# A change to a kernel

A Trainium2 kernel in raw Bass. Each change is traced through the code before it is run; then its result is given, and at the end why.

## The inputs

From the reference program:

~~~python
D_MODEL = 1024
BATCH = 1
SEQ = 1024
DEPTH = 2
GRID_W = 64
CTX_LEN = 256
EPS = 1e-6
Q_BLOCK = 128
ROPE_THETA = 10000.0
F32 = jnp.float32
POOL_WINDOWS = (2, 4, 8, 16)
POOL_GROUP = D_MODEL // 8
POOL_WIDTH = POOL_GROUP * len(POOL_WINDOWS)
DIFF_HEADS = 4
DIFF_HEAD_DIM = 64
DIFF_V_DIM = 2 * DIFF_HEAD_DIM
DIFF_QK_WIDTH = DIFF_HEADS * 2 * DIFF_HEAD_DIM
DIFF_WIDTH = DIFF_HEADS * DIFF_V_DIM
AB_IN_WIDTH = POOL_WIDTH + 2 * DIFF_QK_WIDTH + DIFF_WIDTH
AB_OUT_WIDTH = POOL_WIDTH + DIFF_WIDTH
MLA_HEADS = 16
MLA_NOPE = 64
MLA_ROPE = 32
MLA_QK = MLA_NOPE + MLA_ROPE
MLA_V = 64
MLA_Q_RANK = 384
MLA_KV_RANK = 256
FFN_HIDDEN = -(-(8 * D_MODEL) // (3 * 256)) * 256
N_AB = (DEPTH + 1) // 2
N_MLA = DEPTH // 2
kernel_name = "hybrid_pool_diffattn_mla_prefix_dit"
~~~

The reference program's inputs, by name, type and shape:

~~~text
x: float32 [1, 1024, 1024]
c: float32 [1, 1024]
ctx: float32 [1, 256, 1024]
c_ctx: float32 [1024]
mod_w: float32 [2, 1024, 6144]
mod_b: float32 [2, 6144]
norm_mix_g: float32 [2, 1024]
norm_ffn_g: float32 [2, 1024]
ffn_w_gate: float32 [2, 1024, 2816]
ffn_w_up: float32 [2, 1024, 2816]
ffn_w_down: float32 [2, 2816, 1024]
ab_w_in: float32 [1, 1024, 2048]
ab_w_out: float32 [1, 1024, 1024]
pool_w: float32 [1, 4, 128, 128]
pool_scale: float32 [1, 512]
diff_q_norm_g: float32 [1, 64]
diff_k_norm_g: float32 [1, 64]
diff_lam_q1: float32 [1, 64]
diff_lam_k1: float32 [1, 64]
diff_lam_q2: float32 [1, 64]
diff_lam_k2: float32 [1, 64]
diff_subln_g: float32 [1, 128]
mla_w_dq: float32 [1, 1024, 384]
mla_q_lat_g: float32 [1, 384]
mla_w_uq: float32 [1, 384, 1536]
mla_w_dkv: float32 [1, 1024, 288]
mla_kv_lat_g: float32 [1, 256]
mla_w_ukv: float32 [1, 256, 2048]
mla_q_norm_g: float32 [1, 96]
mla_k_norm_g: float32 [1, 96]
mla_w_out: float32 [1, 1024, 1024]
~~~

## The kernel

This version passes the check below. Parts that the changes do not touch are left out, as marked.

~~~python
from contextlib import ExitStack
import numpy as np
import concourse.bass as bass
from concourse import mybir
F32 = mybir.dt.float32
F32R = mybir.dt.float32r
ALU = mybir.AluOpType
ACT = mybir.ActivationFunctionType
AX = mybir.AxisListType
D = 1024
KT = D // 128
LAT, CTX = 1024, 256
T = LAT + CTX
# ... lines 14 to 18 left out
HEADS1, NOPE, ROPE, VD1 = 16, 64, 32, 64
QK1 = NOPE + ROPE
# ... lines 21 to 26 left out
BANK = 512
CHUNKS = ((0, 512), (512, 512), (1024, 256))
RANGES = ((0, LAT, 0), (LAT, T, 1))
TT = T // 128
QT = LAT // 128
VEC = {}
def _vec_columns():
    at = 0
# ... lines 35 to 56 left out
class Env:
# ... lines 58 to 60 left out
    def sbuf(self, ctx):
        return lambda name, shape, dt: ctx.enter_context(self.nc.sbuf_tensor(name, shape, dt))
    def phase(self, ctx):
# ... lines 64 to 66 left out
        def sem(name):
            self.live.append(self.nc.alloc_semaphore(name=name))
            return self.live[-1]
# ... lines 70 to 94 left out
def free_at_start(eng, counts):
    for s, n in counts:
        eng.sem_inc(s, n)
def products(nc, out, pairs):
    n = 3 * len(pairs)
    at = 0
# ... lines 101 to 108 left out
def attention0(e, qs, ks, vs, P, p1, pt, o_sb, sq, tmp, ahi, alo):
    nc, S = e.nc, e.scratch
    N, PT, RING_P, SHARE = 10 * HEADS0, 6, 6, LAT // 2
    PAIR_COUNT, PERIODS = 5 * HEADS0, 10 * HEADS0 + 12
    first_unit = [sum(len(PAIRS0[y % 5]) for y in range(J)) for J in range(PAIR_COUNT + 1)]
    with ExitStack() as ctx:
        sb, sem = e.phase(ctx)
# ... lines 116 to 122 left out
        M0, CB, M1, TB, OB = 0, 2 * BANK, 2 * BANK + 2 * CTX, 5 * BANK, 7 * BANK
# ... lines 124 to 132 left out
        def unit(J, k):
# ... lines 134 to 164 left out
        with nc.Block() as block:
            @block.sync
            def _(sp):
                def values(h):
                    if h >= 2:
                        sp.wait_ge(s["pv"], 21 * (h - 1))
                    sp.dma_start(vs[:, h % 2, :, :].rearrange("p t v -> p (t v)"), S["v0"][h, :, :]).then_inc(s[f"v{h % 2}"], 16)
# ... lines 172 to 180 left out
            def _(pe):
                def arrived(h):
# ... lines 183 to 185 left out
                    else:
                        pe.wait_ge(s[f"qk{h % 2}"], 192 * ((h + h % 2) // 2))
# ... lines 188 to 229 left out
                def value(u):
# ... lines 231 to 241 left out
                    last.then_inc(s["pv"], 1)
# ... lines 243 to 276 left out
            def _(act):
                def exps(n, m):
                    h, q = divmod(n, 10)
                    a = 0 if q < 8 else LAT
                    if m == 0:
# ... lines 282 to 284 left out
                        src, dst = e.ps[:, M0 + a:M0 + T], P[:, n % RING_P, a:T]
                        total = s0[:, h % 2, q:q + 1]
                    else:
# ... lines 288 to 292 left out
                        src, dst = e.ps[:, M1 - CTX:M1 + LAT - a], p1[n % 2][:, 0:T - a]
                        total = s1[:, n % 2:n % 2 + 1]
                    nc.scalar.activation(dst, src, ACT.Exp, bias=nb[:, n % 4, m:m + 1], accum_out=total).then_inc(s[f"e{m}"], 1)
                def copy(x):
                    u = x[1]
                    act.wait_ge(s["turn"], turn_index[x] + 1)
                    if u >= PT:
                        act.wait_ge(s["pv"], u - PT + 1)
                    nc.scalar.activation(pt[:, u % PT, :], e.ps[:, tbank(x):tbank(x) + BANK], ACT.Copy).then_inc(s["copy"], 1)
                def copy_out(J):
                    h, p = divmod(J, 5)
                    act.wait_ge(s["pv"], first_unit[J + 1])
                    if h >= 2:
                        act.wait_ge(s["tmp"], 5 * (h - 2) + p + 1)
                    nc.scalar.activation(o_sb[:, h % 2, 256 * p:256 * p + 256], e.ps[:, OB:OB + 256], ACT.Copy).then_inc(s["out"], 1)
# ... lines 308 to 419 left out
            def _(pool):
                def combine(n):
# ... lines 422 to 427 left out
                    nc.gpsimd.tensor_tensor(P[:, slot, LAT:T], P[:, slot, LAT:T], p1[x][:, 0:CTX], ALU.add).then_inc(s["comb"], 1)
# ... lines 429 to 439 left out
def pool_mixer(e, ahi, alo, residual, x_dram):
# ... lines 441 to 444 left out
    with ExitStack() as ctx:
        sb, sem = e.phase(ctx)
# ... lines 447 to 451 left out
        s = {x: sem("pm_" + x) for x in ("zero", "weights", "sum", "d", "y", "hi", "lo", "x")}
        arrived = [sem(f"pm_in{g}") for g in range(G)]
        with nc.Block() as block:
# ... lines 455 to 467 left out
            def _(pool):
                for a, b in ((0, PAD), (PAD + LAT, 3 * PAD + LAT), (W - PAD, W)):
                    nc.gpsimd.memset(u[:, :, a:b], 0.0).then_inc(s["zero"], 1)
            def low(dve, g):
                for c, (a, w) in enumerate(CHUNKS):
                    dve.wait_ge(s["hi"], 3 * g + c + 1)
                    x = VEC["pool_scale"][0] + g
                    nc.vector.scalar_tensor_tensor(alo[:, g, a:a + w], e.ps[:, (g % 2) * 3 * BANK + a:(g % 2) * 3 * BANK + a + w],
                                                   e.vec[:, x:x + 1], ahi[:, g, a:a + w].bitcast(F32),
                                                   ALU.mult, ALU.subtract).then_inc(s["lo"], 1)
            @block.vector
            def _(dve):
                dve.wait_ge(s["zero"], 3)
                sums = 0
                for g, w in enumerate(WINDOWS):
# ... lines 483 to 487 left out
                    while m < w:
                        dst = (wa, wb)[m.bit_length() % 2]
# ... lines 490 to 512 left out
                dve.wait_ge(s["lo"], 3 * G)
            @block.tensor
            def _(pe):
                for g in range(G):
                    pe.wait_ge(s["d"], 2 * g + 2)
                    for c, (a, w) in enumerate(CHUNKS):
                        if g >= 2:
                            pe.wait_ge(s["lo"], 3 * (g - 2) + c + 1)
# ... lines 521 to 530 left out
def heads1(e, cqh, cql, ckh, ckl, krt, ssb, spare):
    nc, S = e.nc, e.scratch
    KQ, KK = Q_RANK // 128, KV_RANK // 128
    NQ = HEADS1 * QK1
    OUTS = 4
# ... lines 536 to 539 left out
        at, taken = taken, taken + n
# ... lines 541 to 547 left out
    at = (TT + 1) * ROPE
    krot = e.squares[:, at:at + TT * ROPE].rearrange("p (t f) -> p t f", f=ROPE)
    with ExitStack() as ctx:
        sb, sem = e.phase(ctx)
# ... lines 552 to 555 left out
        oh, ol = sb("h1_oh", [QK1, OUTS, BANK], F32R), sb("h1_ol", [QK1, OUTS, BANK], F32R)
        krb = ra[:, 0:TT, :]
        qg, kg = sb("h1_qgain", [QK1, 1], F32), sb("h1_kgain", [QK1, 1], F32)
        s = {x: sem("h1_" + x) for x in (
            "cons", "whi", "wlo", "tab", "pre", "sw", "rc", "prep", "unitq", "unitk", "unitv", "sqq", "sqk", "ssq", "ssk",
            "sdq", "sdk", "rq", "rk", "rkr", "qs", "ks", "ra", "qrot", "kr", "turn", "hi", "lo", "vhi", "vlo")}
        wfull = [sem(f"h1_wfull{x}") for x in range(7)]
        stored = [sem(f"h1_stored{x}") for x in range(OUTS)]
        vstored = [sem(f"h1_vstored{x}") for x in range(2)]
        QB, KB, VBANK, TB = 0, 3 * BANK, (5 * BANK, 2 * BANK), 6 * BANK
        WORDER = (("q", 0), ("k", 0), ("q", 1), ("k", 1), ("q", 2), ("k", 2), ("k", 3))
        def raw(x):
            kind, n = WORDER[x]
            rows = KQ if kind == "q" else KK
            return qn[:, x % 4, 0:rows * BANK].rearrange("p (k f) -> p k f", f=BANK)
# ... lines 571 to 573 left out
        def split_at(kind, n):
            return WORDER.index((kind, n)) + 1
        TURNS = 8 * 9
        def turn_number(t, u):
            n = 8 * t + u - 20
            return n if 0 <= n < TURNS else None
        def turn_source(n):
            return ("k" if n >= 64 or n // 8 % 2 else "q"), n // 16
        with nc.Block() as block:
            @block.sync
            def _(sp):
                sp.dma_start(tk, e.dram["rope_tab"]).then_inc(s["cons"], 16)
                sp.dma_start(gr, e.dram["rope_g"]).then_inc(s["cons"], 16)
                for x, (kind, n) in enumerate(WORDER):
                    if x >= 4:
                        sp.wait_ge(s["wlo"], x - 3)
                    src = e.dram["w_uq" if kind == "q" else "w_ukv"]
                    sp.dma_start(raw(x), src[n, :, :, :]).then_inc(wfull[x], 16)
                e.clear_old(sp)
                def store_turn(t, u):
                    n = turn_number(t, u)
                    if n is None:
                        return
                    which, g = turn_source(n)
                    dst = S[which + "1"]
                    sp.wait_ge(s["lo"], n + 1)
                    u8 = n % 8
                    for x, buf in enumerate((oh, ol)):
                        to = dst[4 * u8:4 * u8 + 4, :, 256 * g:256 * g + 256].rearrange("(h x) d t -> x d h t", x=2)
                        sp.dma_start(to[x, :, :, :], buf[:, n % OUTS, :].rearrange("p (h t) -> p h t", h=2).bitcast(F32))\
                          .then_inc(stored[n % OUTS], 16)
# ... lines 605 to 615 left out
                for x in range(OUTS):
                    sp.wait_ge(stored[x], 32 * (TURNS // OUTS))
                for x in range(2):
                    sp.wait_ge(vstored[x], 32 * TT)
            @block.gpsimd
            def _(pool):
                pool.wait_ge(s["cons"], 32)
                nc.gpsimd.tensor_scalar(gr[:, 0, :], gr[:, 0, :], QK1 ** -0.5, 1.0, ALU.mult, ALU.mult).then_inc(s["tab"], 1)
# ... lines 624 to 636 left out
                def rope_q(t):
                    x = qn[:, t % 4, :].rearrange("p (h d) -> p h d", d=QK1)
                    pool.wait_ge(s["qs"], 2 * t + 2)
                    if t:
                        pool.wait_ge(s["qrot"], t)
                    nc.gpsimd.tensor_tensor(ra, x[:, :, NOPE:QK1], wide(tq[:, t, 0:32]), ALU.mult).then_inc(s["ra"], 1)
# ... lines 643 to 647 left out
                    nc.gpsimd.tensor_tensor(x[:, :, NOPE:QK1], ra, rb, ALU.add).then_inc(s["qrot"], 1)
# ... lines 649 to 661 left out
            def _(pe):
# ... lines 663 to 665 left out
                def query(t, n):
                    if t == 0:
                        pe.wait_ge(s["wlo"], split_at("q", n))
                    elif n == 0:
                        pe.wait_ge(s["qs"], 2 * t)
                    if t and n == 2:
                        pe.wait_ge(s["vlo"], 2 * t)
                    project(e.ps[:, QB + n * BANK:QB + (n + 1) * BANK], t, cqh, cql, wqh, wql, n, KQ).then_inc(s["unitq"], 1)
                def key(t, n):
                    if t == 0:
                        pe.wait_ge(s["wlo"], split_at("k", n))
                    elif n == 0:
                        pe.wait_ge(s["ks"], t)
                    project(e.ps[:, KB + n * BANK:KB + (n + 1) * BANK], t, ckh, ckl, wkh, wkl, n, KK).then_inc(s["unitk"], 1)
                def value(t, n):
# ... lines 681 to 684 left out
                    if n == 1:
                        pe.wait_ge(s["qs"], 2 * min(t + 1, QT))
                        if t >= QT:
                            pe.wait_ge(s["vlo"], 2 * t)
                    project(e.ps[:, VBANK[n]:VBANK[n] + BANK], t, ckh, ckl, wkh, wkl, 2 + n, KK).then_inc(s["unitv"], 1)
                def turn(t, u):
                    n = turn_number(t, u)
                    if n is None:
                        return
                    which, g = turn_source(n)
                    src = (qn, kn)[which == "k"]
                    if n % 8 == 0:
                        pe.wait_ge(s["qrot" if which == "q" else "kr"], 2 * g + 2)
                        pe.wait_ge(s["qs" if which == "q" else "ks"], 4 * g + 4 if which == "q" else 2 * g + 2)
                    if n >= 2:
                        pe.wait_ge(s["lo"], n - 1)
                    bank = TB + (n % 2) * BANK
                    for x in range(2):
                        for y in range(2):
                            at = bank + x * 256 + y * 128
                            hd = 2 * (n % 8) + x
                            last = nc.tensor.transpose(e.ps[0:QK1, at:at + 128],
                                                       src[:, (2 * g + y) % 4, hd * QK1:(hd + 1) * QK1], e.ident[:])
                    last.then_inc(s["turn"], 1)
                for t in range(TT + 2):
                    for n in range(3):
                        if t < QT:
                            query(t, n)
                        turn(t, n)
                    for n in range(2):
                        if t < TT:
                            key(t, n)
                        turn(t, 3 + n)
                    if t < TT:
# ... lines 719 to 721 left out
                    if t < TT:
# ... lines 723 to 725 left out
            def _(act):
                def split(x):
                    act.wait_ge(wfull[x], 16)
                    nc.scalar.activation(weight(x, 0), raw(x), ACT.Copy).then_inc(s["whi"], 1)
                def high(t, u):
                    n = turn_number(t, u)
                    if n is None:
                        return
                    which, g = turn_source(n)
                    act.wait_ge(s["turn"], n + 1)
                    if n >= OUTS:
                        act.wait_ge(stored[n % OUTS], 32 * (n // OUTS))
                    nc.scalar.activation(oh[:, n % OUTS, :], e.ps[0:QK1, TB + (n % 2) * BANK:TB + (n % 2 + 1) * BANK],
                                         ACT.Copy, scale=(qg, kg)[which == "k"][:, 0:1]).then_inc(s["hi"], 1)
                def square_q(t):
                    act.wait_ge(s["unitq"], 3 * t + 3)
                    if t:
                        act.wait_ge(s["ssk"], t)
                    nc.scalar.activation(sq[:, 0:NQ], e.ps[:, QB:QB + NQ], ACT.Square).then_inc(s["sqq"], 1)
                def square_k(t):
                    act.wait_ge(s["unitk"], 2 * t + 2)
                    if t < QT:
# ... lines 748 to 751 left out
                def root_q(t):
# ... lines 753 to 755 left out
                    nc.scalar.activation(sdq, ssq, ACT.Sqrt, bias=epsq[:, t:t + 1], scale=1.0 / QK1).then_inc(s["sdq"], 1)
                def root_k(t):
# ... lines 758 to 760 left out
                    nc.scalar.activation(sdk, ssk, ACT.Sqrt, bias=epsk[:, t:t + 1], scale=1.0 / QK1).then_inc(s["sdk"], 1)
# ... lines 762 to 771 left out
                for t in range(TT + 2):
# ... lines 773 to 782 left out
                    if t < TT:
# ... lines 784 to 787 left out
                    if t < TT:
# ... lines 789 to 791 left out
            def _(dve):
                def split(x):
                    dve.wait_ge(s["whi"], x + 1)
                    nc.vector.tensor_tensor(weight(x, 1), raw(x), weight(x, 0).bitcast(F32), ALU.subtract).then_inc(s["wlo"], 1)
                def low(t, u):
                    n = turn_number(t, u)
                    if n is None:
                        return
                    which, g = turn_source(n)
                    dve.wait_ge(s["hi"], n + 1)
                    nc.vector.scalar_tensor_tensor(ol[:, n % OUTS, :], e.ps[0:QK1, TB + (n % 2) * BANK:TB + (n % 2 + 1) * BANK],
                                                   (qg, kg)[which == "k"][:, 0:1], oh[:, n % OUTS, :].bitcast(F32),
                                                   ALU.mult, ALU.subtract).then_inc(s["lo"], 1)
                def sum_q(t, half):
                    if half == 0:
                        dve.wait_ge(s["sqq"], t + 1)
                        if t:
                            dve.wait_ge(s["sdq"], t)
                    nc.vector.tensor_reduce(ssq[:, 8 * half:8 * half + 8],
                                            sq[:, half * NQ // 2:(half + 1) * NQ // 2].rearrange("p (h d) -> p h d", d=QK1),
# ... lines 812 to 818 left out
                def scale_q(t, half):
                    if half == 0:
                        dve.wait_ge(s["sdq"], t + 1)
                        if t:
                            dve.wait_ge(s["qs"], 2 * t)
# ... lines 824 to 828 left out
                    nc.vector.tensor_tensor(qn[:, t % 4, cols].rearrange("p (h d) -> p h d", d=QK1),
                                            e.ps[:, QB + cols.start:QB + cols.stop].rearrange("p (h d) -> p h d", d=QK1),
                                            rq[:, 8 * half:8 * half + 8].rearrange("p (h o) -> p h o", o=1)
                                            .broadcast_to([128, HEADS1 // 2, QK1]), ALU.mult).then_inc(s["qs"], 1)
                def scale_k(t):
                    dve.wait_ge(s["sdk"], t + 1)
                    if t >= 2:
                        dve.wait_ge(s["kr"], t - 1)
                        dve.wait_ge(s["ks"], t - 1)
# ... lines 838 to 842 left out
                    nc.vector.tensor_tensor(kn[:, t % 4, :].rearrange("p (h d) -> p h d", d=QK1)[:, :, 0:NOPE],
                                            e.ps[:, KB:KB + 2 * BANK].rearrange("p (h d) -> p h d", d=NOPE),
                                            rk[:, t % 2, :].rearrange("p (h o) -> p h o", o=1).broadcast_to([128, HEADS1, NOPE]),
                                            ALU.mult).then_inc(s["ks"], 1)
# ... lines 847 to 853 left out
                nc.vector.tensor_scalar(wc, ssb[:, 0:TT], 1.0 / KV_RANK, EPS, ALU.mult, ALU.add).then_inc(s["pre"], 1)
                nc.vector.tensor_scalar(epsq, ssb[:, 16:16 + QT], 1.0 / Q_RANK, EPS, ALU.mult, ALU.add).then_inc(s["pre"], 1)
# ... lines 856 to 862 left out
                nc.vector.tensor_scalar(ssr, ssr, 1.0 / QK1, EPS, ALU.mult, ALU.add).then_inc(s["pre"], 1)
# ... lines 864 to 870 left out
                for t in range(TT + 2):
# ... lines 872 to 885 left out
                    if t < TT:
                        value_low(t, 0)
                    low(t, 5)
                    if t < TT:
                        sum_k(t)
                    low(t, 6)
                    if t < TT:
                        value_low(t, 1)
                    low(t, 7)
def attention1(e, oh, ol, residual):
    nc, S = e.nc, e.scratch
    with ExitStack() as ctx:
        sb, sem = e.phase(ctx)
        qs = sb("a1_q", [128, 2, 2, LAT], F32R)
        ks = sb("a1_k", [128, 2, 2, T], F32R)
        vs = sb("a1_v", [128, 2, TT, 3 * VD1], F32R)
        p = sb("a1_p", [128, 2, LAT], F32)
        ph, pl = sb("a1_ph", [128, 2, LAT], F32R), sb("a1_pl", [128, 2, LAT], F32R)
        raw, rec, whole = sb("a1_raw", [128, LAT], F32), sb("a1_recip", [64, LAT], F32), sb("a1_whole", [128, LAT], F32)
        top, neg = sb("a1_top", [128, QT, 3], F32), sb("a1_negmax", [128, QT], F32R)
        ident = sb("a1_ident", [128, 128], F32R)
        s = {x: sem("a1_" + x) for x in ("qk0", "qk1", "v0", "v1", "rows", "aux", "auxr", "neg", "st", "exp", "pl",
                                         "pv", "raw", "rec", "whole", "ohi", "out", "x")}
        OB, XB = 4 * BANK, 6 * BANK
        KS, MAXES = TT, 20
        AUX = MAXES + 2
        UNITS = {1: range(0, 3), 2: range(3, 6), 3: range(6, 9), 4: range(9, 12), 5: range(12, 15), 6: range(15, 18),
                 7: range(18, 20), 8: range(20, 22)}
        def unit(u):
            return (u // 2, u % 2) if u < 16 else (2 * (u - 16), 2)
# ... lines 916 to 919 left out
            head(0, 0, (0, None))
            with each(eng, HEADS1 // 2 - 1) as i:
                head(i * 2 + 1, 1, (i, i))
                head(i * 2 + 2, 0, (i + 1, i))
            head(HEADS1 - 1, 1, (HEADS1 // 2 - 1,) * 2, False)
        with nc.Block() as block:
            @block.sync
            def _(sp):
                free_at_start(sp, [(s["auxr"], 2), (s["exp"], 8), (s["pv"], 2), (s["raw"], 1),
                                   (s["whole"], 1), (s["ohi"], 1), (s["out"], 1), (s["neg"], 1)])
                def load(h, par, first):
                    if not first:
                        sp.wait_ge(s["st"], h * 2 * KS - 2 * KS)
                    for x in range(2):
                        sp.dma_start(qs[0:QK1, par, x, :].bitcast(F32), S["q1"][bass.ds(h * 2 + x, 1), :, :]
                                     .rearrange("o p t -> p (o t)")).then_inc(s[f"qk{par}"], 16)
                        sp.dma_start(ks[0:QK1, par, x, :].bitcast(F32), S["k1"][bass.ds(h * 2 + x, 1), :, :]
                                     .rearrange("o p t -> p (o t)")).then_inc(s[f"qk{par}"], 16)
                    if not first:
                        sp.wait_ge(s["pv"], h * KS - KS + 2)
                    for x, at in ((0, 0), (1, 2 * VD1)):
                        sp.dma_start(vs[:, par, :, at:at + VD1].bitcast(F32),
                                     S["v1"][x, :, :, bass.ds(h * VD1, VD1)].rearrange("t p v -> p t v"))\
                          .then_inc(s[f"v{par}"], 16)
                load(0, 0, True)
# ... lines 945 to 947 left out
                with each(sp, HEADS1 // 2 - 1) as i:
                    load(i * 2 + 2, 0, False)
                    load(i * 2 + 3, 1, False)
                sp.wait_ge(s["x"], 16 * KT)
# ... lines 952 to 964 stand in the diff
                            last = nc.tensor.matmul(e.ps[:, bank + x * 128:bank + (x + 1) * 128],
                                                    neg[:, q:q + 1].broadcast_to([128, 128]), ident[:], start=True, stop=True)
                    elif u < 16:
                        q, c = unit(u)
                        last = nc.tensor.matmul(e.ps[:, bank:bank + BANK], qs[0:QK1, par, 0, q * 128:(q + 1) * 128],
                                                ks[0:QK1, par, 0, c * BANK:(c + 1) * BANK], start=True, stop=True)
                    else:
                        for x in range(2):
                            q = unit(u)[0] + x
                            last = nc.tensor.matmul(e.ps[:, bank + x * CTX:bank + (x + 1) * CTX],
                                                    qs[0:QK1, par, 0, q * 128:(q + 1) * 128],
                                                    ks[0:QK1, par, 0, LAT:T], start=True, stop=True)
                    last.then_inc(s["aux"], 1)
                def scores(h, par, kk, x):
                    k, a = h * KS + kk, x * BANK
                    if kk == 0 and x == 0:
                        pe.wait_ge(s["auxr"], h * AUX + AUX + 2)
                    kh_, kl_ = (ks[0:QK1 + 1, par, x, kk * 128:(kk + 1) * 128] for x in range(2))
                    qh_, ql_ = (qs[0:QK1 + 1, par, y, a:a + BANK] for y in range(2))
                    pe.wait_ge(s["exp"], k * 4 + 2 * x + 2)
                    o = (kk % 2) * 2 * BANK + a
                    products(nc, e.ps[:, o:o + BANK], [(kh_, kl_, qh_, ql_)]).then_inc(s["st"], 1)
                def value(h, par, kk, x):
                    k, a = h * KS + kk, x * BANK
                    if kk == 0 and x == 0:
                        pe.wait_ge(s[f"v{par}"], (h - par) * 16 + 32)
                        pe.wait_ge(s["raw"], h + 1)
                    vone, vl = vs[:, par, kk, 0:2 * VD1], vs[:, par, kk, 2 * VD1:3 * VD1]
                    pe.wait_ge(s["pl"], k * 2 + x + 1)
                    h_, l_ = ph[:, kk % 2, a:a + BANK], pl[:, kk % 2, a:a + BANK]
                    o = OB + a
                    nc.tensor.matmul(e.ps[:, o:o + BANK], vone, h_, start=kk == 0, stop=False)
                    nc.tensor.matmul(e.ps[0:VD1, o:o + BANK], vl, h_, start=False, stop=False)
                    last = nc.tensor.matmul(e.ps[:, o:o + BANK], vone, l_, start=False, stop=kk == KS - 1)
                    if x == 1:
                        last.then_inc(s["pv"], 1)
                def step(h, par, tiles, kk, more):
                    units = list(UNITS.get(kk, ())) if more else []
                    for x in range(2):
                        if kk < KS - 1:
                            scores(h, par, kk + 1, x)
                        elif more:
                            scores(h + 1, 1 - par, 0, x)
                        for u in units[x:x + 1]:
                            aux(h + 1, 1 - par, u)
                    value(h, par, kk, 0)
                    for u in units[2:]:
                        aux(h + 1, 1 - par, u)
# ... lines 1013 to 1019 stand in the diff
            def place(buf, par, tile):
# ... lines 1021 to 1028 stand in the diff
                        nc.vector.tensor_copy(qs[QK1:QK1 + 1, par, 0, x * BANK:(x + 1) * BANK],
                                              e.ps[QK1:QK1 + 1, bank:bank + BANK]).then_inc(s["auxr"], 1)
                        return
                    q, c = unit(u)
                    if u < 16:
                        nc.vector.tensor_reduce(top[:, q:q + 1, c], e.ps[:, bank:bank + BANK], AX.X, ALU.max).then_inc(s["auxr"], 1)
                    else:
                        nc.vector.tensor_reduce(top[:, q:q + 2, c], e.ps[:, bank:bank + BANK].rearrange("p (q k) -> p q k", k=CTX),
                                                AX.X, ALU.max).then_inc(s["auxr"], 1)
                    if u == MAXES - 1:
                        dve.wait_ge(s["auxr"], g * AUX + MAXES + 2)
                        nc.vector.tensor_reduce(neg[:, :], top[:, :, :], AX.X, ALU.max, negate=True).then_inc(s["neg"], 1)
                def step(h, par, tiles, kk, more):
                    if tiles[1] is not None and kk < QT:
                        recip(h - 1, kk)
                    if tiles[1] is not None and kk == QT:
                        divide(h - 1, 1 - par)
                    if more:
                        for u in UNITS.get(kk, ()):
                            if u == 0:
                                dve.wait_ge(s["neg"], h + 2)
                            read_aux(h + 1, 1 - par, u)
                    if kk == QT + 1 and tiles[1] is not None:
                        low(h - 1, 1 - par, tiles[1])
                def recip(g, x):
                    if x == 0:
                        dve.wait_ge(s["raw"], g + 2)
                        dve.wait_ge(s["whole"], g + 1)
                    nc.vector.reciprocal(rec[:, x * 128:(x + 1) * 128], raw[64:128, x * 128:(x + 1) * 128]).then_inc(s["rec"], 1)
                def divide(g, par):
                    dve.wait_ge(s["rec"], g * QT + QT)
                    dve.wait_ge(s["out"], g + 1)
                    nc.vector.tensor_tensor(whole[64 * par:64 * par + 64, :], raw[0:64, :], rec[:, :],
                                            ALU.mult).then_inc(s["whole"], 1)
                def low(g, par, tile):
                    dve.wait_ge(s["ohi"], g + 2)
                    nc.vector.tensor_tensor(place(ol, par, tile), whole[64 * par:64 * par + 64, :],
                                            place(oh, par, tile).bitcast(F32), ALU.subtract).then_inc(s["out"], 1)
                zeros = p[:].rearrange("p x t -> p (x t)")[QK1:QK1 + 1, :]
                nc.vector.memset(zeros, 0.0).then_inc(s["rows"], 1)
                nc.vector.tensor_copy(ident[:], e.ident[:]).then_inc(s["rows"], 1)
                dve.wait_ge(s["rows"], 2)
                for par in range(2):
                    nc.vector.tensor_scalar(ks[QK1:QK1 + 1, par, 0, :], zeros[:, 0:T], 1.0, None, ALU.add).then_inc(s["rows"], 1)
                    nc.vector.tensor_copy(ks[QK1:QK1 + 1, par, 1, :], zeros[:, 0:T]).then_inc(s["rows"], 1)
                    nc.vector.tensor_copy(qs[QK1:QK1 + 1, par, 1, :], zeros[:, 0:LAT]).then_inc(s["rows"], 1)
# ... lines 1075 to 1081 stand in the diff
                divide(HEADS1 - 1, 1)
                low(HEADS1 - 1, 1, HEADS1 // 2 - 1)
                dve.wait_ge(s["out"], HEADS1 + 1)
            @block.scalar
            def _(act):
                def step(h, par, tiles, kk, more):
                    k = h * KS + kk
                    for x in range(2):
                        act.wait_ge(s["st"], k * 2 + x + 1)
                        if x == 0:
                            act.wait_ge(s["pv"], k + 1)
                        c = slice(x * BANK, (x + 1) * BANK)
                        b = e.ps[:, (kk % 2) * 2 * BANK + x * BANK:(kk % 2) * 2 * BANK + (x + 1) * BANK]
                        nc.scalar.activation(ph[:, kk % 2, c], b, ACT.Exp).then_inc(s["exp"], 1)
                        nc.scalar.activation(p[:, kk % 2, c], b, ACT.Exp).then_inc(s["exp"], 1)
                    if kk == 0 and tiles[1] is not None:
                        copy_out(h - 1)
                    if kk == QT and tiles[1] is not None:
                        high(h - 1, 1 - par, tiles[1])
                def copy_out(g):
                    act.wait_ge(s["pv"], g * KS + KS + 2)
                    act.wait_ge(s["whole"], g + 1)
                    nc.scalar.activation(raw[:, :], e.ps[:, OB:OB + LAT], ACT.Copy).then_inc(s["raw"], 1)
                def high(g, par, tile):
                    act.wait_ge(s["whole"], g + 2)
                    nc.scalar.activation(place(oh, par, tile), whole[64 * par:64 * par + 64, :], ACT.Copy).then_inc(s["ohi"], 1)
# ... lines 1108 to 1111 left out
            def _(pool):
                def step(h, par, tiles, kk, more):
                    k = h * KS + kk
                    for x in range(2):
                        pool.wait_ge(s["exp"], k * 4 + 2 * x + 2 + 8)
                        c = slice(x * BANK, (x + 1) * BANK)
                        nc.gpsimd.tensor_tensor(pl[:, kk % 2, c], p[:, kk % 2, c], ph[:, kk % 2, c].bitcast(F32),
                                                ALU.subtract).then_inc(s["pl"], 1)
                walk(pool, step)
def krb_sq(krt, sq):
    return sq[:, 0:TT * ROPE].rearrange("p (t f) -> p t f", f=ROPE)
def partial(nc, out, pairs, k0, k1):
    n = len(pairs)
    for k in range(k0, k1):
        sh, sl, mh, ml = pairs[k]
        for x, (a, b) in enumerate(((sh, mh), (sh, ml), (sl, mh))):
            last = nc.tensor.matmul(out, a, b, start=k == 0 and x == 0, stop=k == n - 1 and x == 2)
    return last
def mixer_ffn(e, name, stream, h, hi, lo, n_tok, w_out, w_ffn, layer, hidden, latents=None, out=None):
# ... lines 1131 to 1134 left out
    which = 2 * layer + 1
# ... lines 1136 to 1138 left out
    first = Piece(stream, slots(16, 4), 1)
# ... lines 1140 to 1148 left out
    with ExitStack() as ctx:
        sb, sem = e.phase(ctx)
# ... lines 1151 to 1162 left out
        s = {x: sem(f"{name}_{x}") for x in ("chunk", "res", "sq", "add", "sum", "rms", "rstd", "bc", "tmp", "nhi", "nwhole",
                                              "lo0", "lo1", "gate", "silu", "up", "prod", "hi", "lo", "down", "out", "vdone", "cond",
                                              "conds", "modb")}
        vfull = [sem(f"{name}_vfull{y}") for y in range(ROWS)]
        if latents:
            t = {x: sem(f"{name}_t_{x}") for x in ("sq", "acc", "sum", "rms", "rstd", "bc", "tmp", "nhi", "nwhole", "lo0", "lo1",
# ... lines 1169 to 1176 left out
            TB = 6 * BANK
        else:
            stored = sem(f"{name}_stored")
# ... lines 1180 to 1191 left out
        def bank(J):
# ... lines 1193 to 1224 left out
        with nc.Block() as block:
            @block.sync
            def _(sp):
# ... lines 1228 to 1249 left out
                if latents:
                    for j in range(6):
                        if j == 3:
                            sp.wait_ge(s["out"], pairs * NB + 2)
                            for k in range(KT):
                                sp.dma_start(e.scratch["h"][k, :, :], h[:, k, 0:LAT]).then_inc(t["spill"], 16)
# ... lines 1256 to 1264 left out
            def _(pool):
# ... lines 1266 to 1289 left out
                def accumulate(x):
# ... lines 1291 to 1293 left out
                    dst = total[:, (x // 8) * BANK:(x // 8 + 1) * BANK] if x < 16 else part[:, 0:BANK]
                    nc.gpsimd.tensor_tensor(dst, dst, sq[:, square_slot(x), :], ALU.add).then_inc(t["acc"], 1)
# ... lines 1296 to 1312 left out
            def _(pe):
# ... lines 1314 to 1368 left out
                def down(p, i, j, pair, between=None):
                    block_ready(e, pe, p, i, j + 1)
                    pe.wait_ge(s["lo"], pair * 2 * n + 2 * n)
# ... lines 1372 to 1427 left out
                for x, (j, c) in enumerate(ljobs):
                    if c == 0:
                        block_ready(e, pe, latp, 0, j)
                    if x >= 3:
                        if x - 3 in lrope:
                            pe.wait_ge(t["kr"], lrope.index(x - 3) + 1)
                        else:
                            pe.wait_ge(t["lo"], lsplit.index(x - 3) + 1)
# ... lines 1436 to 1458 left out
            def _(act):
# ... lines 1460 to 1547 left out
                def tail_square(x):
                    act.wait_ge(s["out"], (pairs - 1) * NB + x + 3)
                    y = square_count(x)
                    if x < 16:
                        m, a, w, _ = last_uses[x][0]
                        src = h[:, m, a:a + w]
                        dst = total[:, a:a + w] if x in (0, 8) else sq[:, y % 2, :]
                    else:
                        m = last_uses[x][0][0]
                        src = h[:, m:m + 2, LAT:T]
                        dst = (part[:, 0:BANK] if x == 16 else sq[:, y % 2, :]).rearrange("p (m t) -> p m t", m=2)
# ... lines 1559 to 1564 left out
                def evict(x):
# ... lines 1566 to 1580 left out
                    dst = tot if j in (0, Q0) else part
# ... lines 1582 to 1641 left out
                    nc.vector.tensor_tensor(total[:, a:a + w], total[:, a:a + w], sq[:, x % 2, 0:w], ALU.add).then_inc(s["add"], 1)
# ... lines 1643 to 1774 left out
                        nc.vector.tensor_tensor(tot[:, a:a + w], tot[:, a:a + w], part[:, a:a + w], ALU.add).then_inc(t["add"], 1)
# ... lines 1776 to 1798 left out
        e.nc.vector.scalar_tensor_tensor(junk, rows, 1.0, cond[c], ALU.mult, ALU.mult, accum_out=out[:, c:c + 1]).then_inc(done, 1)
def front(e, hi, lo, x, qs, ks):
    nc, S = e.nc, e.scratch
    V, K, Q, U = V0, K0, Q0_, U0
    PEMODS, FIRST, MODS, LATER, RAW = 8, 8, 16, 24, 2
    H = HEADS0
    with ExitStack() as ctx:
        sb, sem = e.phase(ctx)
# ... lines 1807 to 1809 left out
        raw = sb("f_raw", [128, RAW, 1024], F32)
# ... lines 1811 to 1815 left out
        at = -(-nc.sbuf_base // 32) * 32
# ... lines 1817 to 1820 left out
        oh, ol = sb("f_oh", [128, 3, BANK], F32R), sb("f_ol", [128, 3, BANK], F32R)
# ... lines 1822 to 1852 left out
        def bank(p, t):
# ... lines 1854 to 1868 left out
        with nc.Block() as block:
            @block.sync
            def _(sp):
# ... lines 1872 to 1881 left out
                def store_v(t):
                    y3 = ordinal["v", t] % 3
                    sp.wait_ge(s["vcopy"], t + 1)
                    dst = S["v0"].rearrange("h p (t v) -> t p h v", v=VD0)
# ... lines 1886 to 1888 left out
                def store_turn(n):
                    j, u, y3 = n % 10 // 2, n % 2, ordinal["t", n] % 3
                    dst = S["k0" if n < 10 else "q0"]
# ... lines 1892 to 2038 left out
            def _(pe):
# ... lines 2040 to 2086 left out
                def unit(i):
# ... lines 2088 to 2118 left out
            def _(act):
# ... lines 2120 to 2181 left out
                def unit(i):
# ... lines 2183 to 2398 left out
def _walk0():
# ... lines 2400 to 2404 left out
    turns, outs, rows = {}, [], {}
# ... lines 2406 to 2431 left out
def program(nc, dram, out):
# ... lines 2433 to 2435 left out
    with top:
        sb = e.sbuf(top)
        def sem(name):
            return top.enter_context(nc.semaphore(name))
# ... lines 2440 to 2444 left out
        e.ps = top.enter_context(nc.psum_tensor("ps", [128, 8 * BANK], F32))
        e.vec, e.ident, e.sel = sb("vec", [128, NVEC], F32), sb("ident", [128, 128], F32), sb("sel", [128, 130], F32)
# ... lines 2447 to 2473 left out
        ks = [at_left(f"a0_k{x}", 139264 - 30720 * x, [128, 2, 2, T], F32R) for x in range(2)]
        qs = [at_left(f"a0_q{x}", 159744 - 30720 * x, [128, 2, T], F32R) for x in range(2)]
        with ExitStack() as c:
# ... lines 2477 to 2479 left out
            lo = nc.alloc_sbuf_tensor_at("mix0_lo", [128, KT, T], F32R, offset=at)
# ... lines 2481 to 2483 left out
        at, size = nc.sbuf_top, 4 * LAT * Q_RANK // 128
# ... lines 2485 to 2487 left out
        with ExitStack() as c:
            hid = e.sbuf(c)("hidden0", [128, 4, T], F32R)
            with ExitStack() as c2:
                hi, lo = acts(c2, "mixed0")
                P, p1 = at_left("a0_p", 0, [128, 6, T], F32), at_left("a0_p1", 30720, [128, T], F32)
                sq, vs = at_left("a0_sq", 194560, [128, 2, T], F32), at_left("a0_v", 61440, [128, 2, TT, VD0], F32)
# ... lines 2494 to 2507 left out
        with ExitStack() as c:
            hi, lo = acts(c, "o1", LAT)
# ... lines 2510 to 2534 left out
def _lay_out(i):
# ... lines 2536 to 2586 left out
    sel = np.ones((128, 130), np.float32)
# ... lines 2588 to 2607 left out
~~~

## The check

Each version is built for the chip and then run in the instruction-level simulator with its race detector on. The run must end, and the outputs must be finite and agree with the reference within bounds. A version can fail by a data race, a semaphore race, a deadlock, NaN or inf, wrong values, a read of memory that it has not written, or a refusal by the build. The simulator fills memory that was never written with NaN and refuses most reads of bytes that still belong to an earlier tile.

## Change 1, to the kernel above

~~~diff
--- before.py
+++ after.py
@@ -952,13 +952,18 @@
                 e.clear_old(sp)
             @block.tensor
             def _(pe):
-                def aux(g, par, u):
+                def aux(g, par, u, first=False):
                     bank = XB + (u % 2) * BANK
+                    if first:
+                        bank = (XB, XB + BANK, OB, OB + BANK)[u % 4]
                     if u == 0:
-                        pe.wait_ge(s[f"qk{par}"], (g - par) * 32 + 64)
+                        pe.wait_ge(s[f"qk{par}"], 32 if first else (g - par) * 32 + 64)
                     if u == MAXES:
                         pe.wait_ge(s["neg"], g + 2)
-                    pe.wait_ge(s["auxr"], g * AUX + u + 1)
+                    if not first:
+                        pe.wait_ge(s["auxr"], g * AUX + u + 1)
+                    elif u >= 4:
+                        pe.wait_ge(s["auxr"], u - 1)
                     if u >= MAXES:
                         for x in range(4):
                             q = (u - MAXES) * 4 + x
@@ -1013,7 +1018,8 @@
                     value(h, par, kk, 1)
                 pe.wait_ge(s["rows"], 8 + 2)
                 for u in range(AUX):
-                    aux(0, 0, u)
+                    aux(0, 0, u, True)
+                pe.wait_ge(s["qk0"], 64)
                 for x in range(2):
                     scores(0, 0, 0, x)
                 walk(pe, step)
@@ -1021,8 +1027,8 @@
                 return buf[64 * par:64 * par + 64, bass.ds(tile, 1), 0:LAT].rearrange("p o t -> p (o t)")
             @block.vector
             def _(dve):
-                def read_aux(g, par, u):
-                    bank = XB + (u % 2) * BANK
+                def read_aux(g, par, u, first=False):
+                    bank = (XB, XB + BANK, OB, OB + BANK)[u % 4] if first else XB + (u % 2) * BANK
                     dve.wait_ge(s["aux"], g * AUX + u + 1)
                     if u >= MAXES:
                         x = u - MAXES
@@ -1075,7 +1081,7 @@
                     nc.vector.tensor_copy(vs[:, par, :, VD1:2 * VD1], e.sel[:, 2:2 + VD1].rearrange("p (o v) -> p o v", o=1)
                                           .broadcast_to([128, TT, VD1])).then_inc(s["rows"], 1)
                 for u in range(AUX):
-                    read_aux(0, 0, u)
+                    read_aux(0, 0, u, True)
                 walk(dve, step)
                 for x in range(QT):
                     recip(HEADS1 - 1, x)
~~~

### Trace

1. The diff, hunk by hunk.
 - `aux(g, par, u, first=False)`: with `first`, the PSUM bank becomes `(XB, XB + BANK, OB, OB + BANK)[u % 4]`. The `qk{par}` wait becomes 32 in place of 64, and the `auxr` wait is skipped for u < 4 and is `u - 1` from u = 4.
 - PE prologue: `aux(0, 0, u, True)` for 22 units, then a new `pe.wait_ge(s["qk0"], 64)` before `scores(0, 0, 0, x)`.
 - `read_aux(..., first=False)`: the same four-bank rotation on the read side.
 - Vector prologue: `read_aux(0, 0, u, True)`.

2. Bank agreement. OB = 4*512 and XB = 6*512, so units 0, 1, 2, 3 go to PSUM banks 6, 7, 4, 5, and unit 4 goes back to 6. The read side uses the same tuple and the same `u % 4`. For u = 20 and 21 the banks are 6 and 7 on both sides. Each access stays within 512 fp32 columns, which is one bank. Operands and engines are unchanged, so nothing new needs a legality check.

3. Bank reuse inside the prologue: is the `auxr` count right? `free_at_start` gives `auxr` 2, and each `read_aux` adds 1.
 - u = 4 overwrites bank 6 of unit 0. One read is needed, total 3, and the wait is `u - 1` = 3.
 - u = 11 overwrites unit 7's bank. Eight reads are needed, total 10, and the wait is 10.
 - u = 21 overwrites unit 17's bank. Eighteen reads are needed, total 20, and the wait is 20.
 Units 0 to 3 write banks unused so far in this phase. The count closes.

4. Could dropping the `auxr` wait starve the reads or make a cycle? The Vector side waits `aux >= u + 1`, which PE raises unit by unit. Unit 19 is followed by `dve.wait_ge(s["auxr"], 22)`, which is 2 + 20, and then the `neg` increment. `free_at_start` also gives `neg` 1, so unit 20's `pe.wait_ge(s["neg"], 2)` is met. There is no cycle.

5. OB is also the accumulator of `value`. Can the first value matmul overwrite a unit not yet read? `scores(0, 0, 0, 0)` waits `auxr >= 0*22 + 22 + 2` = 24, which is all 22 reads, and it precedes `value` on PE. The first `value` matmul has `start=kk == 0`, so it starts afresh in its bank whatever the aux matmuls left. Scalar's `copy_out(0)` needs `pv >= 0 + 10 + 2` = 12, long after. This closes on the 24 wait.

6. The step from head 0's four-bank rotation to head 1's two banks. aux(1, 1, 0) uses bank 6, last used by unit 20, and waits `auxr >= 22 + 0 + 1` = 23, which is 2 plus 21 reads. Unit 1 uses bank 7, last used by unit 21, and waits 24. Both fit. Later heads keep the old formula.

7. Now the load wait. `load(0, 0, True)` skips the `st` wait and issues, in order, all adding 16 to `qk0`:
 - x = 0: `qs[0:96, 0, 0, :]`, then `ks[0:96, 0, 0, :]`;
 - x = 1: `qs[0:96, 0, 1, :]`, then `ks[0:96, 0, 1, :]`.
 No wait stands between the four, so all four can be in flight together and the total is 64. `load(2, 0, False)` is held by `sp.wait_ge(s["st"], ...)`, so it cannot add before scores run.

8. Which bytes do the first units need? For u < 16 the matmul takes `qs[0:QK1, par, 0, ...]` and `ks[0:QK1, par, 0, ...]`, and units 16 to 19 also take index 0 on that axis. The first two DMAs of step 7 are the right bytes, and 32 is their sum. The suspicion: does `qk0 >= 32` mean those two have landed?

9. The Trainium skill's page on DMA says that each transfer's 16 is made of single increments from up to 16 engines that finish independently, and that completion is not first-in first-out per issuing engine. It adds that when transfers in flight share one semaphore, a later one's early completions can fill the count of an earlier one. So 32 can be reached by, for instance, both x = 1 transfers plus nothing of x = 0, or by a mixture of the four. Issue order on the SP queue gives no order here.

10. Is there another edge that orders the x = 0 pair before PE? The PE prologue waits `rows >= 8 + 2`, which Vector raises for the constant rows and which says nothing of DMA. The `aux`, `auxr` and `neg` waits all follow from matmuls already started. The new `qk0 >= 64` stands after the 22 units, so it protects only `scores`. Nothing printed orders the first matmul after the two x = 0 transfers.

11. Do the other waits on DMA semaphores accept partial sums? `act.wait_ge(wfull[x], 16)` has one semaphore per transfer. `pool.wait_ge(s["cons"], 32)` takes the sum of the two loads printed on it. `v{par}` waits for `(h - par) * 16 + 32`, both transfers of the head. The old `(g - par) * 32 + 64` was the sum of all four transfers of head g, with the next head of that parity held by `st`. Only the new 32 is a proper part of what is in flight.

12. The new 64 wait: four transfers of 16, nothing else able to add yet. It is the whole sum and closes. For head 2, `aux` waits 2*32 + 64 = 128, also whole.

13. Weighing. The bank rotation, the `auxr` counts and the handover of OB all close. The fault is the wait `qk0 >= 32`, which different increments can meet because four unordered DMAs feed one semaphore. Its effect would be a PE read of `qs` or `ks` that no edge orders after the DMA write, so a data race stands behind it as the second label. The wait on an ambiguous count is met first, on unit 0, before any operand is read. Wrong values or NaN would need an unlucky completion order. The forecast is a semaphore race; a pass would need the check to treat transfers of one queue as completing in order.

Verdict before the run: it fails with a semaphore race (chance of passing: 10 in 100).

### Result

The version failed with a semaphore race.

~~~text
SemaphoreRace: PE (I-12565) waits for semaphore $177 a1_qk0 >= 32, which can be met by SP (I-12396) (incremented it to 16), SP (I-12397) (incremented it to 32) and also by SP (I-12398) (incremented it to 48), SP (I-12399) (incremented it to 64): on hardware the wait may pass after either.
~~~

## Trying a fix

Steps 7 to 10 already found this fault. SP's I-12396 and I-12397 are the x = 0 pair that PE's 32 on `a1_qk0` is meant to count; I-12398 and I-12399 are the x = 1 pair that can fill it. A repair can give each pair its own semaphore and whole counts.

~~~diff
--- before.py
+++ after.py
@@ -905,5 +905,5 @@
         top, neg = sb("a1_top", [128, QT, 3], F32), sb("a1_negmax", [128, QT], F32R)
         ident = sb("a1_ident", [128, 128], F32R)
-        s = {x: sem("a1_" + x) for x in ("qk0", "qk1", "v0", "v1", "rows", "aux", "auxr", "neg", "st", "exp", "pl",
+        s = {x: sem("a1_" + x) for x in ("qk0", "qk1", "ql0", "ql1", "v0", "v1", "rows", "aux", "auxr", "neg", "st", "exp", "pl",
                                          "pv", "raw", "rec", "whole", "ohi", "out", "x")}
         OB, XB = 4 * BANK, 6 * BANK
@@ -932,8 +932,9 @@
                         sp.wait_ge(s["st"], h * 2 * KS - 2 * KS)
                     for x in range(2):
+                        full = s[("qk", "ql")[x] + str(par)]
                         sp.dma_start(qs[0:QK1, par, x, :].bitcast(F32), S["q1"][bass.ds(h * 2 + x, 1), :, :]
-                                     .rearrange("o p t -> p (o t)")).then_inc(s[f"qk{par}"], 16)
+                                     .rearrange("o p t -> p (o t)")).then_inc(full, 16)
                         sp.dma_start(ks[0:QK1, par, x, :].bitcast(F32), S["k1"][bass.ds(h * 2 + x, 1), :, :]
-                                     .rearrange("o p t -> p (o t)")).then_inc(s[f"qk{par}"], 16)
+                                     .rearrange("o p t -> p (o t)")).then_inc(full, 16)
                     if not first:
                         sp.wait_ge(s["pv"], h * KS - KS + 2)
@@ -958,5 +959,5 @@
                         bank = (XB, XB + BANK, OB, OB + BANK)[u % 4]
                     if u == 0:
-                        pe.wait_ge(s[f"qk{par}"], 32 if first else (g - par) * 32 + 64)
+                        pe.wait_ge(s[f"qk{par}"], (g - par) * 16 + 32)
                     if u == MAXES:
                         pe.wait_ge(s["neg"], g + 2)
@@ -985,4 +986,5 @@
                     if kk == 0 and x == 0:
                         pe.wait_ge(s["auxr"], h * AUX + AUX + 2)
+                        pe.wait_ge(s[f"ql{par}"], (h - par) * 16 + 32)
                     kh_, kl_ = (ks[0:QK1 + 1, par, x, kk * 128:(kk + 1) * 128] for x in range(2))
                     qh_, ql_ = (qs[0:QK1 + 1, par, y, a:a + BANK] for y in range(2))
@@ -1020,5 +1022,4 @@
                 for u in range(AUX):
                     aux(0, 0, u, True)
-                pe.wait_ge(s["qk0"], 64)
                 for x in range(2):
                     scores(0, 0, 0, x)
~~~

Each semaphore now takes two transfers of 16 per head of its parity, so 32, 64 and so on are whole sums, and `st` holds the next load until PE has passed both waits. `aux` reads only index 0; index 1 is first read in `scores`, behind `ql`. The `auxr` counts stay ordered, since SP frees them before its loads. Remaining risks are the two extra semaphores, an extra register expression in the loop and left-out lines; a pass is likely. Chance of passing: 88 in 100.

The patched version passed the check.

The pass confirms that whole sums on `qk` and `ql` close the race; the patched version was not run on a chip. The patch cures the fault and adds no order among the four transfers. Giving each pair its own semaphore is not the only repair: SP could also wait for the first 32 before it issues the x = 1 pair, or unit 0 could wait for 64, which gives up the early start. It keeps the early start and the four-bank rotation whole, at the price of two semaphores. It also lets later heads' `aux` units wait for the x = 0 pair alone, which the change did not ask for and no run tested by itself.

## Why change 1 failed

The rule that decides the case is the one on the Trainium skill's DMA page: completion is not first-in first-out per issuing engine, so a wait on a semaphore shared by transfers in flight together, with no order among them, is sound only at their whole sum. Before the change the wait for 64 was that sum, and no order among the transfers mattered. A chip would be harmed too: unit 0 could multiply `qs` or `ks` bytes not yet landed.

The trace in hindsight. Steps 7 to 10 decided it, and their conclusion holds. The first example in step 9 is wrong: by the same page an engine's increment lands only after that engine's earlier writes, and transfers of 96 partitions all spread over the same 16 engines, so the x = 1 pair cannot fill the 32 with nothing of x = 0. A mixture can: eight engines that finish all four transfers give 32 while the other eight have landed nothing. Recounting the `auxr` waits (3, 10 and 20 for units 4, 11 and 21, then 23 and 24 for head 1) gives the same numbers. Step 3 could have added that SP's 2 on `auxr` comes before its loads, hence before unit 0 and every Vector increment, so those waits are unambiguous. The result settles the doubt left in step 13: for the count of this wait, the check does not take the four transfers as completing in order. The patched version passes with the bank rotation and its `auxr` waits unchanged.

To carry over. When a change lowers a wait on a semaphore fed by several transfers in flight so as to start on the first ones, check that the new value is the full sum of all that can be in flight when the wait passes. An increment left out of the sum is safe only if it is ordered after the wait or after the increments that the wait counts; otherwise the value does not say which transfers landed.
